# A change to a kernel

A Trainium2 kernel in Tile for eight cores. Each change is traced through the code before it is run; then its result is given, and at the end why.

## The inputs

From the reference program:

~~~python
D_MODEL = 2048
BATCH = 1
SEQ = 512
DEPTH = 1
MIX_WIDTH = D_MODEL
DIFF_WIDTH = MIX_WIDTH // 2
MLA_WIDTH = MIX_WIDTH - DIFF_WIDTH
DH_DIFF = 64
DV_DIFF = 2 * DH_DIFF
H_DIFF = DIFF_WIDTH // DV_DIFF
QK_NOPE = 128
QK_ROPE = 64
QK_HEAD = QK_NOPE + QK_ROPE
V_MLA = 128
H_MLA = MLA_WIDTH // V_MLA
Q_LORA = 512
KV_LORA = 256
ROPE_THETA = 10000.0
D_FF = ((8 * D_MODEL + 3 * 256 - 1) // (3 * 256)) * 256
REL_BUCKETS = 32
REL_MAX_DIST = 128
Q_BLOCK = 128
EPS = 1e-6
Q_DIFF_COLS = H_DIFF * 2 * DH_DIFF
K_DIFF_COLS = H_DIFF * 2 * DH_DIFF
V_DIFF_COLS = H_DIFF * DV_DIFF
IN_COLS = Q_DIFF_COLS + K_DIFF_COLS + V_DIFF_COLS + Q_LORA + KV_LORA + QK_ROPE
kernel_name = "hybrid_diffattn_mla_adaln_encoder"
_drawn_inputs = setup_float32
def setup_float32(seed: int = 0) -> dict:
    key = jax.random.key(0)
    ks = jax.random.split(key, 24)
    f32 = jnp.float32
    L = DEPTH
    def w(k, shape, fan_in, scale=1.0):
        return jax.random.normal(k, shape, f32) * (scale * fan_in ** -0.5)
    def gain(k, shape):
        return 1.0 + 0.02 * jax.random.normal(k, shape, f32)
    return {
        "x": jax.random.normal(ks[0], (BATCH, SEQ, D_MODEL), f32),
        "c": jax.random.normal(ks[1], (BATCH, D_MODEL), f32),
        "rel_bias": 0.5 * jax.random.normal(ks[2], (REL_BUCKETS, H_DIFF), f32),
        "w_ada": w(ks[3], (L, D_MODEL, 6 * D_MODEL), D_MODEL, 0.5),
        "b_ada": 0.1 * jax.random.normal(ks[4], (L, 6 * D_MODEL), f32),
        "g_norm1": gain(ks[5], (L, D_MODEL)),
        "w_in": w(ks[6], (L, D_MODEL, IN_COLS), D_MODEL),
        "g_q_diff": gain(ks[7], (L, DH_DIFF)),
        "g_k_diff": gain(ks[8], (L, DH_DIFF)),
        "lambda_vecs": 0.1 * jax.random.normal(ks[9], (L, 4, DH_DIFF), f32),
        "g_subln": gain(ks[10], (L, DV_DIFF)),
        "g_q_a": gain(ks[11], (L, Q_LORA)),
        "w_q_b": w(ks[12], (L, Q_LORA, H_MLA * QK_HEAD), Q_LORA),
        "g_kv_a": gain(ks[13], (L, KV_LORA)),
        "w_kv_b": w(ks[14], (L, KV_LORA, H_MLA * (QK_NOPE + V_MLA)), KV_LORA),
        "g_q_mla": gain(ks[15], (L, QK_HEAD)),
        "g_k_mla": gain(ks[16], (L, QK_HEAD)),
        "w_out": w(ks[17], (L, MIX_WIDTH, D_MODEL), MIX_WIDTH),
        "g_norm2": gain(ks[18], (L, D_MODEL)),
        "w_gate": w(ks[19], (L, D_MODEL, D_FF), D_MODEL),
        "w_up": w(ks[20], (L, D_MODEL, D_FF), D_MODEL),
        "w_down": w(ks[21], (L, D_FF, D_MODEL), D_FF),
    }
def setup_float32(seed=0):
    import zlib
    import numpy as np
    out = dict(_drawn_inputs(seed))
    spreads = {}
    factors = {'rel_bias': 3.503,
     'g_norm1': 8.0,
     'g_q_diff': 8.0,
     'g_k_diff': 8.0,
     'lambda_vecs': 8.0,
     'g_subln': 24.239,
     'g_q_a': 8.0,
     'w_q_b': 3.462,
     'g_kv_a': 8.0,
     'g_q_mla': 8.0,
     'g_k_mla': 8.0,
     'g_norm2': 8.0}
    for name, (base, spread) in spreads.items():
        noise = np.random.default_rng([zlib.crc32(name.encode()), seed]).standard_normal(out[name].shape)
        drawn = base * np.exp(spread * noise) if base else spread * noise
        out[name] = __import__('jax').numpy.asarray(drawn.astype(out[name].dtype))
    for name, factor in factors.items():
        out[name] = (out[name] * factor).astype(out[name].dtype)
    return out
def setup_inputs():
    return {k: jnp.asarray(v).astype(jnp.bfloat16) for k, v in setup_float32(0).items()}
~~~

## The kernel

This version passes the check below. Parts that the changes do not touch are left out, as marked.

~~~python
import math
import numpy as np
import ml_dtypes
from concourse import mybir
import concourse.bass as bass
from concourse.expressions import smin
AF = mybir.ActivationFunctionType
ALU = mybir.AluOpType
AX = mybir.AxisListType
BF = mybir.dt.bfloat16
F32 = mybir.dt.float32
FH = mybir.dt.float16
G = [list(range(8))]
EPS = 1e-6
S, D, FF = 512, 2048, 5632
FC = FF // 8
BUCKET_STEPS = [1, 2, 3, 4, 5, 6, 7, 8, 12, 16, 23, 32, 46, 64, 91]
SYNC = mybir.DependencyInfo(mybir.DependencyClass.Sync, mybir.DependencyReason.DATA)
def input_shard_spec():
    e8 = ("core_a", "core_b", "hbm")
    return {
        "rel_bias": (None, e8),
# ... lines 23 to 34 left out
    ident = np.eye(128)
    blk = (p[:, None] // 64 == p[None, :] // 64).astype(np.float64)
# ... lines 37 to 52 left out
def kernel(tc, ins, outs):
# ... lines 54 to 59 left out
    d_f = nc.dram_tensor("k_f", [1, 1024], BF)
    KB = 1024
    from contextlib import ExitStack
    es = ExitStack()
    big = es.enter_context(tc.sbuf_pool(name="big", bufs=1))
    per = es.enter_context(tc.sbuf_pool(name="per", bufs=1))
    psum = es.enter_context(tc.psum_pool(name="psum", bufs=8))
    def B(shape, dt, off, name):
        return big.tile(shape, dt, name=name, offset=off)
    def P(shape, dt, name):
        return per.tile(shape, dt, name=name)
    def PS(shape, name, dt=F32):
        return psum.tile(shape, dt, name=name, tag="b")
    lat_g = B([128, 8, 512], FH, 0, "lat_g")
    at_gd = B([128, 8, 512], BF, 8 * KB, "at_gd")
    at_gm = B([128, 8, 512], BF, 16 * KB, "at_gm")
    A0 = 80 * KB
# ... lines 77 to 79 left out
    wq = B([128, 16, 128], BF, A0 + 36 * KB, "wq")
    wk = B([128, 16, 128], BF, A0 + 40 * KB, "wk")
    wv = B([128, 16, 128], BF, A0 + 44 * KB, "wv")
    ada_off = [A0 + 48 * KB, A0 + 56 * KB, A0 + 64 * KB, 72 * KB]
    cb = P([128, 768], BF, "cb")
    ident, blk, ones, perm, dup, flip = [cb[:, i * 128:(i + 1) * 128] for i in range(6)]
# ... lines 86 to 91 left out
    AB = P([128, 2], F32, "AB")
# ... lines 93 to 104 left out
    mega = es.enter_context(ExitStack())
    att = mega.enter_context(tc.sbuf_pool(name="att", bufs=1))
    def T(shape, dt, name, tag=None, bufs=None):
        return att.tile(shape, dt, name=name, tag=tag or name, bufs=bufs)
    rot = {}
    def RT(shape, dt, name, base, size, n):
        c = rot.get(name, 0)
        rot[name] = c + 1
        return B(shape, dt, base + size * (c % n), f"{name}_{c}")
    dma_hist = []
    def paced(out_, in_, depth=3):
        d = nc.sync.dma_start(out=out_, in_=in_)
        if len(dma_hist) >= depth:
            tc.add_manual_dep(d.ins, dma_hist[-depth].ins.name, SYNC, reason="pace")
        dma_hist.append(d)
    def load(out_, in_):
        nc.sync.dma_start(out=out_, in_=in_)
    smalls = []
    ET = mybir.EngineType
    order = es.enter_context(ExitStack())
    order.enter_context(tc.manual_schedule(engines={ET.SP}))
    CE = {ET.PE, ET.Activation, ET.DVE}
    front = ExitStack()
    front.enter_context(tc.manual_schedule(engines=CE))
    nc.scalar.add_instruction(mybir.InstLoadActFuncSet(name=nc.get_next_instruction_name(), act_func_set_id=6, ins=[], outs=[]))
    rowsA = T([32, 128], BF, "rowsA")
    rowsB = T([13, 128], BF, "rowsB")
    load(rowsA[0:16, :], ins["c"][0].rearrange("(a b) -> a b", b=128))
    load(x_sb[:, 0, :], ins["x"][0, 0:128, :])
    load(cb[:], d_cb[:, :])
    for t in range(1, 4):
        dma_hist.append(nc.sync.dma_start(out=x_sb[:, t, :], in_=ins["x"][0, t * 128:(t + 1) * 128, :]))
    pid = nc.sync.partition_id()
    mod0 = ins["w_ada"][0]
    win = ins["w_in"][0]
    loff = smin(pid * 128, 704)
    ada = {}
    def load_ada(m, slot, parts=4):
        tl = B([128, 16, 256], BF, ada_off[slot], f"ada{m}")
        ada[m] = tl
        n = 16 // parts
        for h in range(parts):
            paced(tl[:, h * n:(h + 1) * n, :],
                  mod0[h * n * 128:(h + 1) * n * 128, bass.ds(pid * 256 + m * 2048, 256)].rearrange("(t p) c -> p t c", p=128))
    def load_win(tl, base, hs=(0, 4, 8, 12)):
        for h in hs:
            if smalls:
                load(*smalls.pop(0))
            paced(tl[:, h:h + 4, :], win[h * 128:(h + 4) * 128, bass.ds(base, 128)].rearrange("(t p) c -> p t c", p=128))
    wqb = T([128, 4, 192], FH, "wqb")
    wqs = T([128, 4, 128], FH, "wqs")
    wkv = T([128, 2, 256], FH, "wkv")
    oh = T([32, 1024], BF, "oh")
    relb = T([32, 1], BF, "relb")
    lam_in = T([128, 256], BF, "lam_in")
    xsl = T([128, 4, 256], BF, "xsl")
    bview = ins["b_ada"].rearrange("o (m c) -> (o m) c", m=6)
    for j in range(2):
        load(rowsA[16 + 6 * j:22 + 6 * j, :], bview[:, bass.ds(pid * 256 + j * 128, 128)])
    load(rowsA[28:30, :], ins["g_norm1"].rearrange("o (a b) -> (o a) b", b=128))
    load(rowsA[30:32, :], ins["g_norm2"].rearrange("o (a b) -> (o a) b", b=128))
    load_ada(1, 0)
    load(oh[:], d_oh[:, :])
    load(relb[:], ins["rel_bias"][:, :])
    load_win(wl, loff + 3072)
    load_ada(0, 1)
    epsb = P([128, 1], F32, "epsb")
    nc.vector.memset(epsb[:], EPS)
    nc.vector.memset(rowsB[:], 0.0)
    nc.gpsimd.memset(onesF[:], 1.0)
    def rsqrt(dst, src, scale, post=0.0, eps=EPS):
        nc.scalar.activation(dst, src, AF.Ln, scale=scale, bias=eps)
        nc.scalar.activation(dst, dst, AF.Exp, scale=-0.5, bias=post)
    ss = T([128, 4], F32, "ss")
    rs = T([128, 4], F32, "rs")
    def sumsq(eng, t, c0, c1, dst):
        jk = B([128, c1 - c0], BF, 24 * KB + 4 * KB * t + 2 * c0, f"junk{t}_{c0}")
        src = x_sb[:, t, c0:c1]
        if eng == 0:
            nc.scalar.activation(jk[:], src, AF.Square, accum_out=dst)
        else:
            nc.vector.tensor_tensor_reduce(out=jk[:], in0=src, in1=src, scale=1.0, scalar=0.0,
                                           op0=ALU.mult, op1=ALU.add, accum_out=dst)
    cact = T([16, 128], FH, "cact")
    cT = P([128, 16], FH, "cT")
    ce = T([16, 128], F32, "ce")
    nc.scalar.activation(ce[:], rowsA[0:16, :], AF.Exp, scale=-1.0)
    nc.vector.tensor_scalar(out=ce[:], in0=ce[:], scalar1=1.0, scalar2=None, op0=ALU.add)
    nc.vector.reciprocal(ce[:], ce[:])
    nc.vector.tensor_tensor(out=cact[:], in0=rowsA[0:16, :], in1=ce[:], op=ALU.mult)
    nc.vector.tensor_copy(identH[:], ident)
    nc.vector.tensor_copy(identF[:], ident)
    pc = PS([128, 16], "pc", FH)
    nc.tensor.transpose(pc[:], cact[:], identH[0:16, 0:16])
    nc.vector.tensor_copy(cT[:], pc[:])
    pts = {}
    hB = hT[:].bitcast(BF)
    def trans(t):
        for h in range(2):
            pt = PS([128, 8, 128], f"pt{t}{h}", BF)
            pts[t, h] = pt
            for k in range(8):
                kk = h * 8 + k
                nc.tensor.transpose(pt[:, k, :], x_sb[:, t, kk * 128:(kk + 1) * 128], ident)
    def ev(t):
        for h in range(2):
            dst = hB[:, h * 8:(h + 1) * 8, t * 128:(t + 1) * 128]
            if h == 0:
                nc.scalar.copy(dst, pts[t, h][:])
            else:
                nc.vector.tensor_copy(dst, pts[t, h][:])
# ... lines 216 to 226 left out
    pa = PS([128, 32], "pa", BF)
    nc.tensor.transpose(pa[:], rowsA[:], ident[0:32, 0:32])
    nc.vector.tensor_copy(colA[:], pa[:])
    bcol = lambda m: colA[:, 16 + m:28:6]
    mv_hook, anchor = [], []
    def matvec(m):
        pm = PS([128, 2], f"pm{m}")
        for j in range(2):
            for k in range(16):
                i_ = nc.tensor.matmul(pm[:, j:j + 1], ada[m][:, k, j * 128:(j + 1) * 128], cT[:, k:k + 1], start=k == 0, stop=k == 15)
                if mv_hook:
                    mv_hook[0](i_)
        return pm
    def modcol(m, dst):
        nc.vector.tensor_tensor(out=dst, in0=matvec(m)[:], in1=bcol(m), op=ALU.add)
    b1g = T([128, 2], F32, "b1g")
    def modscale(m, g, dst):
        nc.vector.scalar_tensor_tensor(out=b1g[:], in0=bcol(m), scalar=1.0, in1=g, op0=ALU.add, op1=ALU.mult)
        pm = matvec(m)
        nc.vector.tensor_tensor(out=dst, in0=pm[:], in1=g, op=ALU.mult)
        nc.vector.tensor_tensor(out=dst, in0=dst, in1=b1g[:], op=ALU.add)
    modscale(1, colA[:, 28:30], AB[:, 0:2])
    pwm = PS([128, 512], "pwm")
    for _ in range(6):
        nc.tensor.matmul(pwm[:], ident, cb[:, 0:512], start=True, stop=True)
    frow = T([1, 1024], BF, "frow")
    for h in range(2):
        pf = PS([1, 512], f"pf{h}")
        nc.tensor.matmul(pf[:], relb[:], oh[:, h * 512:(h + 1) * 512], start=True, stop=True)
        nc.scalar.copy(frow[:, h * 512:(h + 1) * 512], pf[:])
    def small(out_, in_):
        smalls.append((out_, in_))
    small(rowsB[0:4, :], ins["g_q_a"].rearrange("o (a b) -> (o a) b", b=128))
    small(rowsB[4:6, :], ins["g_kv_a"].rearrange("o (a b) -> (o a) b", b=128))
    row = lambda n, a, b, r, off=0: small(rowsB[r:r + 1, off:off + b - a], ins[n][:, a:b])
    for base, nm in ((6, "g_q_mla"), (8, "g_k_mla")):
        row(nm, 0, 128, base)
        row(nm, 128, 192, base + 1, 64)
    row("g_q_diff", 0, 64, 10, 64)
    row("g_k_diff", 0, 64, 11, 64)
    row("g_subln", 0, 128, 12)
    load_win(wk, pid * 128 + 1024)
    smalls.insert(0, (d_f[:, :], frow[:]))
    tfl = T([128, 896], BF, "tfl")
    smalls.insert(5, (tfl[:], bass.AP(d_f, 0, [[1, 128], [1, 896]])))
    load_win(wq, pid * 128)
    load_win(wv, pid * 128 + 2048)
    paced(wqb[:].bitcast(BF), ins["w_q_b"][0].rearrange("(t p) c -> p t c", p=128))
    paced(wkv[:].bitcast(BF), ins["w_kv_b"][0].rearrange("(t p) c -> p t c", p=128))
    paced(cs[:], d_cs[:, :])
    load(lam_in[:], ins["lambda_vecs"].rearrange("o a b -> o (a b)").to_broadcast([128, 256]))
    paced(xsl[:], ins["x"][0, :, bass.ds(pid * 256, 256)].rearrange("(t p) c -> p t c", p=128))
    load_ada(4, 2)
    b2b = P([128, 8, 2], FH, "b2b")
    xA = P([128, 2, 512], F32, "xA")
    gA = P([128, 2], F32, "gA")
    wmh = []
    def fw(f, k):
        if f == 10:
            return wmh[0][:, k, :]
        i = f // 2
        if i < 2:
            return wgu[f % 2, 0][:, k, i * 128:(i + 1) * 128]
        return wgu[f % 2, 1][:, k, (i - 2) * 128:(i - 1) * 128]
    def ffn_bias(f0, f1):
        pbf = PS([128, f1 - f0], f"pbf{f0}")
        for f in range(f0, f1):
            for k in range(16):
                i_ = nc.tensor.matmul(pbf[:, f - f0:f - f0 + 1], fw(f, k), b2b[:, k // 2, k % 2:k % 2 + 1], start=k == 0, stop=k == 15)
                if mv_hook:
                    mv_hook[0](i_)
        nc.vector.tensor_copy(biasg[:, f0:f1], pbf[:])
    wgu = {}
    rg = dict(replica_groups=G)
    with tc.collective(shared_outs=[Ag[:], B1g[:], lat_g[:], at_gd[:], at_gm[:], B2g[:]], sems=6, **rg) as cc:
        def gather(sem, dst, src, pat="R p f -> S p R f"):
            n = cc.remote_dma_broadcast_einops(dst, src, remote_sem=cc.sems[sem], repeat=pat)
            cc.wait_inc(cc.sems[sem], n, acquire=[dst])
        gather(0, Ag[:], AB[:, 0:2])
        prs_ = PS([128, 512], "prs")
        def rs_row(t):
            dr = T([128, 128], FH, "dr", bufs=4)
            nc.vector.tensor_scalar(out=dr[:], in0=ident, scalar1=rs[:, t:t + 1], scalar2=None, op0=ALU.mult)
            drs.append(dr)
        drs = []
        for k in range(16):
            if k in (8, 12):
                rs_row((k - 8) // 2)
                rs_row((k - 8) // 2 + 1)
            nc.vector.tensor_scalar(out=hT[:, k, :], in0=hB[:, k, :], scalar1=Ag[:, k // 2, k % 2:k % 2 + 1], scalar2=None, op0=ALU.mult)
        def proj(w, p, k0, k1):
            for k in range(k0, k1):
                nc.tensor.matmul(p[:], w[:, k, :], hT[:, k, :], start=k == 0, stop=k == 15)
        pl = PS([128, 512], "pl")
        proj(wl, pl, 0, 16)
        for t in range(4):
            nc.tensor.matmul(prs_[:, t * 128:(t + 1) * 128], ones, drs[t][:], start=True, stop=True)
        rsb = T([128, 512], F32, "rsb")
        nc.scalar.copy(rsb[:], prs_[:])
        B1 = T([128, 2], FH, "B1")
        modcol(0, B1[:])
        gather(5, B1g[:], B1[:])
        bsb = T([128, 4], F32, "bsb")
        def unscale(p, name):
            t_ = RT([128, 512], F32, "un", A0 + 12 * KB, 2 * KB, 2)
            nc.vector.tensor_tensor(out=t_[:], in0=p[:], in1=rsb[:], op=ALU.mult)
            return t_
        def bias(w, i):
            pb_ = PS([128, 1], f"pb{i}")
            for k in range(16):
                nc.tensor.matmul(pb_[:], w[:, k, :], B1g[:, k // 2, k % 2:k % 2 + 1], start=k == 0, stop=k == 15)
            nc.vector.tensor_copy(bsb[:, i:i + 1], pb_[:])
            return bsb[:, i:i + 1]
        pk = PS([128, 512], "pk")
        proj(wk, pk, 0, 8)
        lat = T([128, 512], FH, "lat")
        bl = bias(wl, 0)
        tl = unscale(pl, "l")
        nc.scalar.activation(lat[:], tl[:], AF.Identity, bias=bl)
        gather(1, lat_g[:], lat[:])
        proj(wk, pk, 8, 16)
        bk = bias(wk, 1)
        def rstd_bc(p, n):
            r = RT([128, 512], F32, "rbc", A0, 2 * KB, 3)
            rsqrt(r[:], p[:], 1.0 / n, eps=epsb[:])
            return r
        def square(p, b, name):
            sq = T([128, 512], BF, "sq_" + name, tag="sq", bufs=3)
            nc.scalar.activation(sq[:], p[:], AF.Square, bias=b)
            return sq
        def stat(sq, m, n):
            pst = PS([128, 512], "pst")
            nc.tensor.matmul(pst[:], m, sq[:], start=True, stop=True)
            return rstd_bc(pst, n)
        tk = unscale(pk, "k")
        sqk_ = square(tk, bk, "k")
        pq = PS([128, 512], "pq")
        proj(wq, pq, 0, 10)
        rk_ = stat(sqk_, blk, 64)
        kT = T([128, 512], FH, "kT")
        nc.vector.scalar_tensor_tensor(out=kT[:], in0=tk[:], scalar=bk, in1=rk_[:], op0=ALU.add, op1=ALU.mult)
        proj(wq, pq, 10, 16)
        bq = bias(wq, 2)
        tq = unscale(pq, "q")
        sqq_ = square(tq, bq, "q")
        pb = PS([128, 13], "pb", BF)
        nc.tensor.transpose(pb[:], rowsB[:], ident[0:13, 0:13])
        nc.vector.tensor_copy(colB[:], pb[:])
        cpe = T([128, 2], BF, "cpe")
        cdf = T([128, 2], BF, "cdf")
        nc.vector.tensor_copy(cpe[:], pb[:, 7:10:2])
        nc.vector.tensor_copy(cdf[:], pb[:, 10:12])
        pv = PS([128, 512], "pv")
        proj(wv, pv, 0, 4)
        pe2 = PS([128, 4], "pe2")
        nc.tensor.matmul(pe2[:, 0:2], perm, cpe[:], start=True, stop=True)
        nc.tensor.matmul(pe2[:, 2:4], dup, cdf[:], start=True, stop=True)
        nc.vector.tensor_copy(colB[:, 7:10:2], pe2[:, 0:2])
        nc.vector.tensor_copy(colB[:, 10:12], pe2[:, 2:4])
        gqk, csub = T([128, 1], F32, "gqk"), T([128, 1], F32, "csub")
        nc.vector.tensor_tensor(out=gqk[:], in0=colB[:, 10:11], in1=colB[:, 11:12], op=ALU.mult)
        nc.vector.tensor_scalar(out=gqk[:], in0=gqk[:], scalar1=-0.125, scalar2=None, op0=ALU.mult)
        nc.vector.tensor_scalar(out=kT[:], in0=kT[:], scalar1=gqk[:], scalar2=None, op0=ALU.mult)
        nc.vector.tensor_scalar(out=csub[:], in0=colB[:, 12:13], scalar1=0.8, scalar2=None, op0=ALU.mult)
        nc.vector.tensor_scalar(out=colB[:, 6:8], in0=colB[:, 6:8], scalar1=2.0 ** -6, scalar2=None, op0=ALU.mult)
        for k in range(4):
            nc.gpsimd.tensor_scalar(out=wqb[:, k, :], in0=wqb[:, k, :].bitcast(BF), scalar1=colB[:, k:k + 1], scalar2=0.0, op0=ALU.mult, op1=ALU.add)
        for k in range(2):
            nc.gpsimd.tensor_scalar(out=wkv[:, k, :], in0=wkv[:, k, :].bitcast(BF), scalar1=colB[:, 4 + k:5 + k], scalar2=0.0, op0=ALU.mult, op1=ALU.add)
        nc.gpsimd.tensor_copy(wqs[:, :, 0:64], wqb[:, :, 128:192])
        nc.gpsimd.tensor_copy(wqs[:, :, 64:96], wqb[:, :, 160:192])
        nc.gpsimd.tensor_copy(wqs[:, :, 96:128], wqb[:, :, 128:160])
        proj(wv, pv, 4, 6)
        rq_ = stat(sqq_, blk, 64)
        qT = T([128, 512], FH, "qT")
        nc.vector.scalar_tensor_tensor(out=qT[:], in0=tq[:], scalar=bq, in1=rq_[:], op0=ALU.add, op1=ALU.mult)
        proj(wv, pv, 6, 16)
        bv = bias(wv, 3)
        vT = T([128, 512], BF, "vT")
        tv = unscale(pv, "v")
        nc.scalar.activation(vT[:], tv[:], AF.Identity, bias=bv)
        tb = T([128, 896], BF, "tb")
        for h in range(2):
            pf = PS([128, 448], f"pg{h}")
            nc.tensor.matmul(pf[:], flip, tfl[:, h * 448:(h + 1) * 448], start=True, stop=True)
            nc.scalar.copy(tb[:, h * 448:(h + 1) * 448], pf[:])
        load_ada(2, 0)
        load_ada(3, 1)
        wo = B([128, 16, 256], BF, 72 * KB, "wo")
        for h in range(0, 16, 4):
            paced(wo[:, h:h + 4, :], ins["w_out"][0, h * 128:(h + 4) * 128, :].rearrange("(t p) c -> p t c", p=128))
        for b, (c0, c1) in enumerate(((0, 256), (256, 704))):
            for n, nm in enumerate(("w_gate", "w_up")):
                w_ = B([128, 16, c1 - c0], BF, ([24, 40][b] + n * (c1 - c0) // 32) * KB, f"w{n}{b}")
                wgu[n, b] = w_
                st = 4 - 2 * b
                for h in range(0, 16, st):
                    paced(w_[:, h:h + st, :], ins[nm][0, h * 128:(h + st) * 128, c0:c1].rearrange("(t p) c -> p t c", p=128))
        st_ = {}
        def dlog(i):
            prs = []
            sm = T([128, 2], F32, "smd", bufs=3)
            pls = []
            for c in range(2):
                pl_ = PS([128, 512], "plg")
                r0 = c * 64
                nc.tensor.matmul(pl_[:], qT[r0:r0 + 64, i * 128:(i + 1) * 128], kT[r0:r0 + 64, :], start=True, stop=True)
                pls.append(pl_)
            for c in range(2):
                pl_ = pls[c]
                nm = T([128, 1], F32, "nm", bufs=4)
                o0 = 384 - 128 * i
                nc.vector.tensor_tensor_reduce(out=pl_[:], in0=pl_[:], in1=tb[:, o0:o0 + 512], scale=1.0, scalar=3.0e38,
                                               op0=ALU.add, op1=ALU.min, accum_out=nm[:])
                pr = RT([128, 512], BF, "pr", A0 + 24 * KB, KB, 5)
                nc.scalar.activation(pr[:], pl_[:], AF.Exp, scale=-1.0, bias=nm[:], accum_out=sm[:, c:c + 1])
                prs.append(pr)
            rc = T([128, 2], F32, "rcd", bufs=3)
            nc.vector.reciprocal(rc[:], sm[:])
            nc.vector.tensor_tensor(out=rc[:, 1:2], in0=rc[:, 1:2], in1=nlam[:], op=ALU.mult)
            dgs = []
            for c in range(2):
                dg = T([128, 128], BF, "dg", bufs=6)
                nc.vector.tensor_scalar(out=dg[:], in0=ident, scalar1=rc[:, c:c + 1], scalar2=None, op0=ALU.mult)
                dgs.append(dg)
            st_[i] = list(zip(prs, dgs))
        def att_t(i, parts, po, v):
            aT = RT([128, 4, 128], BF, "aT", A0 + 29 * KB, KB, 3)
            pT = PS([128, 4, 128], "pT")
            for kt in range(4):
                for n, (pr, dg) in enumerate(parts):
                    nc.tensor.matmul(pT[:, kt, :], pr[:, kt * 128:(kt + 1) * 128], dg[:],
                                     start=n == 0, stop=n == len(parts) - 1)
            if i % 2:
                nc.scalar.copy(aT[:], pT[:])
            else:
                nc.vector.tensor_copy(aT[:], pT[:])
            def pv_():
                for kt in range(4):
                    nc.tensor.matmul(po[:, i * 128:(i + 1) * 128], v[:, kt, :], aT[:, kt, :], start=kt == 0, stop=kt == 3)
            return pv_
        lj = T([128, 64], F32, "lj", bufs=2)
        lj2 = T([128, 64], F32, "lj", bufs=2)
        ls = T([128, 2], F32, "ls")
        def lam():
            nc.vector.tensor_tensor_reduce(out=lj[:], in0=lam_in[:, 0:64], in1=lam_in[:, 64:128], scale=1.0, scalar=0.0,
                                           op0=ALU.mult, op1=ALU.add, accum_out=ls[:, 0:1])
            nc.vector.tensor_tensor_reduce(out=lj2[:], in0=lam_in[:, 128:192], in1=lam_in[:, 192:256], scale=1.0, scalar=0.0,
                                           op0=ALU.mult, op1=ALU.add, accum_out=ls[:, 1:2])
            nc.scalar.activation(ls[:], ls[:], AF.Exp)
            nc.vector.tensor_tensor(out=nlam[:], in0=ls[:, 1:2], in1=ls[:, 0:1], op=ALU.subtract)
            nc.vector.tensor_scalar(out=nlam[:], in0=nlam[:], scalar1=0.2, scalar2=None, op0=ALU.subtract)
        lam()
        front.close()
        dlog(0)
        pvt = PS([128, 4, 128], "pvt", BF)
        for i in range(4):
            nc.tensor.transpose(pvt[:, i, :], vT[:, i * 128:(i + 1) * 128], ident)
        vd = T([128, 4, 128], BF, "vd")
        nc.scalar.copy(vd[:], pvt[:])
        sqv = B([128, 2, 512], BF, A0 + 10 * KB, "sqv")
        sqc = B([128, 4, 512], BF, A0 + 6 * KB, "sqc")
        nc.gpsimd.tensor_tensor(out=sqv[:], in0=lat_g[:, 4:6, :], in1=lat_g[:, 4:6, :], op=ALU.mult)
        nc.gpsimd.tensor_tensor(out=sqc[:], in0=lat_g[:, 0:4, :], in1=lat_g[:, 0:4, :], op=ALU.mult)
        pzk = PS([128, 512], "pzk")
        for k in range(2):
            nc.tensor.matmul(pzk[:], wkv[:, k, 0:128], lat_g[:, 4 + k, :], start=k == 0, stop=k == 1)
        pst2 = PS([128, 512], "pst")
        for k in range(2):
            nc.tensor.matmul(pst2[:], ones, sqv[:, k, :], start=k == 0, stop=k == 1)
        r1 = rstd_bc(pst2, 256)
        kn = B([128, 512], FH, A0 + 18 * KB, "kn")
        nc.vector.tensor_tensor(out=kn[:], in0=pzk[:], in1=r1[:], op=ALU.mult)
        pkp = PS([128, 512], "pkp")
        nc.tensor.matmul(pkp[:], perm, lat_g[:, 6, :], start=True, stop=True)
        sqkp = B([64, 512], BF, A0 + 15 * KB, "sqkp")
        nc.scalar.activation(sqkp[:], pkp[0:64, :], AF.Square)
        kr = B([128, 512], FH, A0 + 19 * KB, "kr")
        nc.vector.scalar_tensor_tensor(out=kr[:], in0=pkp[:], scalar=colB[:, 9:10], in1=cs[:], op0=ALU.mult, op1=ALU.mult)
        dlog(1)
        po = PS([128, 512], "po")
        pz = [PS([128, 512], "pzn"), PS([128, 512], "pzp")]
        for k in range(4):
            nc.tensor.matmul(pz[0][:], wqb[:, k, 0:128], lat_g[:, k, :], start=k == 0, stop=k == 3)
        pv_ = att_t(0, st_[0], po, vd)
        for k in range(4):
            nc.tensor.matmul(pz[1][:], wqs[:, k, :], lat_g[:, k, :], start=k == 0, stop=k == 3)
        sqn = B([128, 512], BF, A0 + 12 * KB, "sqn")
        sqp = B([64, 512], BF, A0 + 13 * KB, "sqp")
        nc.scalar.activation(sqn[:], pz[0][:], AF.Square)
        nc.scalar.activation(sqp[:], pz[1][0:64, :], AF.Square)
        qn = B([128, 512], FH, A0 + 16 * KB, "qn")
        qp = B([128, 512], FH, A0 + 17 * KB, "qp")
        nc.scalar.mul(qn[:], pz[0][:], colB[:, 6:7])
        nc.vector.scalar_tensor_tensor(out=qp[:], in0=pz[1][:], scalar=colB[:, 7:8], in1=cs[:], op0=ALU.mult, op1=ALU.mult)
        pv_()
        dlog(2)
        sqk = B([128, 512], BF, A0 + 14 * KB, "sqk")
        nc.vector.tensor_tensor(out=sqk[:], in0=kn[:], in1=kn[:], op=ALU.mult)
        pst3 = PS([128, 512], "pst")
        nc.tensor.matmul(pst3[:], ones, sqk[:], start=True, stop=False)
        nc.tensor.matmul(pst3[:], ones[0:64, :], sqkp[:], start=False, stop=True)
        rk = rstd_bc(pst3, 192)
        pkd = PS([128, 512], "pkd")
        nc.tensor.matmul(pkd[:], dup, kr[:], start=True, stop=True)
        knT = B([128, 512], FH, A0 + 20 * KB, "knT")
        kpT = B([128, 512], FH, A0 + 21 * KB, "kpT")
        nc.vector.scalar_tensor_tensor(out=knT[:], in0=kn[:], scalar=colB[:, 8:9], in1=rk[:], op0=ALU.mult, op1=ALU.mult)
        nc.vector.tensor_tensor(out=kpT[:], in0=pkd[:], in1=rk[:], op=ALU.mult)
        pv_ = att_t(1, st_[1], po, vd)
        pss = PS([128, 3, 4], "pss")
        o1 = ones[:, 0:1]
        for i in range(4):
# ... lines 540 to 544 left out
            for k in range(2):
                nc.tensor.matmul(pss[:, 2, i:i + 1], sqv[:, k, sl], o1, start=k == 0, stop=k == 1)
        u1 = T([128, 4], F32, "u1")
        rq = T([128, 4], F32, "rq")
        rvp = T([128, 4], F32, "rvp")
        nc.vector.tensor_scalar(out=u1[:], in0=pss[:, 1, :], scalar1=192.0 * EPS / 512.0, scalar2=192.0 * EPS * EPS, op0=ALU.mult, op1=ALU.add)
        nc.vector.tensor_tensor(out=u1[:], in0=pss[:, 0, :], in1=u1[:], op=ALU.add)
        nc.scalar.activation(rq[:], u1[:], AF.Ln, scale=2.0 ** -12)
        nc.scalar.activation(rq[:], rq[:], AF.Exp, scale=-0.5)
        rsqrt(rvp[:], pss[:, 2, :], 1.0 / 256, eps=epsb[:])
        pv_()
        dlog(3)
        pvm = PS([128, 4, 128], "pvm")
        for i in range(4):
            for k in range(2):
                nc.tensor.matmul(pvm[:, i, :], lat_g[:, 4 + k, i * 128:(i + 1) * 128], wkv[:, k, 128:256], start=k == 0, stop=k == 1)
        vm = B([128, 4, 128], BF, A0 + 23 * KB, "vm")
        for i in range(4):
            nc.scalar.mul(vm[:, i, :], pvm[:, i, :], rvp[:, i:i + 1])
        pv_ = att_t(2, st_[2], po, vd)
        sm_ = {}
        def mlog(i):
            sl = slice(i * 128, (i + 1) * 128)
            pl_ = PS([128, 512], "plg")
            anchor.insert(0, nc.tensor.matmul(pl_[:], qn[:, sl], knT[:], start=True, stop=False))
            nc.tensor.matmul(pl_[:], qp[:, sl], kpT[:], start=False, stop=True)
            nm = T([128, 1], F32, "nm", bufs=4)
            nc.vector.tensor_reduce(out=nm[:], in_=pl_[:], axis=AX.X, op=ALU.max, negate=True)
            nc.vector.tensor_tensor(out=nm[:], in0=nm[:], in1=rq[:, i:i + 1], op=ALU.mult)
            pr = RT([128, 512], BF, "pr", A0 + 24 * KB, KB, 5)
            sm = T([128, 1], F32, "smm", bufs=2)
            nc.scalar.activation(pr[:], pl_[:], AF.Exp, scale=rq[:, i:i + 1], bias=nm[:], accum_out=sm[:])
            rc = T([128, 1], F32, "rcm", bufs=2)
            nc.vector.reciprocal(rc[:], sm[:])
            dg = T([128, 128], BF, "dg", bufs=6)
            nc.vector.tensor_scalar(out=dg[:], in0=ident, scalar1=rc[:], scalar2=None, op0=ALU.mult)
            sm_[i] = [(pr, dg)]
        pv_()
        mlog(0)
        pv_ = att_t(3, st_[3], po, vd)
        mlog(1)
        NS = mybir.DependencyInfo(mybir.DependencyClass.NoSync, mybir.DependencyReason.DATA)
        def late(i):
            tc.add_manual_dep(i.ins, anchor[0].ins.name, NS, reason="order")
        mv_hook.append(late)
        modscale(4, colA[:, 30:32], A2[:])
        modcol(2, gt1[:])
        nc.vector.tensor_tensor(out=gA[:], in0=gt1[:], in1=A2[:], op=ALU.mult)
        modcol(3, B2[:])
        for j in range(2):
            px = PS([128, 4, 128], f"px{j}", BF)
            for t in range(4):
                late(nc.tensor.transpose(px[:, t, :], xsl[:, t, j * 128:(j + 1) * 128], ident))
            nc.scalar.copy(xTs[:, j, :], px[:].rearrange("p a b -> p (a b)"))
            nc.vector.tensor_scalar(out=xA[:, j, :], in0=px[:].rearrange("p a b -> p (a b)"), scalar1=A2[:, j:j + 1], scalar2=None, op0=ALU.mult)
        mv_hook.clear()
        gather(4, B2g[:], B2[:])
        nc.vector.tensor_copy(b2b[:], B2g[:])
        pv_()
        sqo = square(po, 0.0, "o")
        ro = stat(sqo, ones, 128)
        od = T([128, 512], BF, "od")
        nc.vector.scalar_tensor_tensor(out=od[:], in0=po[:], scalar=csub[:], in1=ro[:], op0=ALU.mult, op1=ALU.mult)
        gather(2, at_gd[:], od[:])
        pom = PS([128, 512], "pom")
        pv0 = att_t(0, sm_[0], pom, vm)
        mlog(2)
        pv0()
        pv1 = att_t(1, sm_[1], pom, vm)
        mlog(3)
        pv1()
        pv2 = att_t(2, sm_[2], pom, vm)
        pv2()
        pv3 = att_t(3, sm_[3], pom, vm)
        pv3()
        mv_hook.append(late)
        ffn_bias(0, 4)
        mv_hook.clear()
        om = B([128, 512], BF, A0 + 22 * KB, "om")
        nc.scalar.copy(om[:], pom[:])
        gather(3, at_gm[:], om[:])
        back = es.enter_context(ExitStack())
        back.enter_context(tc.manual_schedule(engines=CE))
        pw = [PS([128, 512], f"pw{j}") for j in range(2)]
        for src, base in ((at_gd, 0), (at_gm, 8)):
            for j in range(2):
                for h in range(8):
                    nc.tensor.matmul(pw[j][:], wo[:, base + h, j * 128:(j + 1) * 128], src[:, h, :],
                                     start=base + h == 0, stop=base + h == 15)
    dgf = [P([128, 128], F32, f"dgf{j}") for j in range(2)]
    def gt2_bc():
        modcol(5, gt2[:])
        pgb = PS([128, 256], "pgb")
        for j in range(2):
            nc.vector.tensor_scalar(out=dgf[j][:], in0=identF[:], scalar1=gt2[:, j:j + 1], scalar2=None, op0=ALU.mult)
            nc.tensor.matmul(pgb[:, j * 128:(j + 1) * 128], onesF[:], dgf[j][:], start=True, stop=True)
        nc.scalar.copy(gbc[:], pgb[:])
    mega.close()
    wdp = es.enter_context(tc.sbuf_pool(name="wdp", bufs=1, reuse_waits="tile"))
    wd = wdp.tile([128, 8, 5, 256], BF, name="wd")
    wdm = wdp.tile([128, 8, 256], BF, name="wdm")
# ... lines 646 to 650 left out
    FO = dict(gt=(0, 2, 2), sil=(4, 2, 2), R2=(8, 2, 1), ut=(10, 2, 2), actl=(14, 1, 5), u=(0, 1, 2), sq1=(2, 1, 2),
              st=(4, 1, 1), actm=(72, 1, 1), xr=(19, 4, 1), o1=(77, 1, 2), ob=(79, 0.5, 2))
    def F(shape, dt, name, tag=None, bufs=None):
        o, n, b = FO[tag or name]
        return RT(shape, dt, tag or name, int(o * KB), int(n * KB), b)
    with tc.collective(shared_outs=[t[:] for t in act_g + [actm_g] + u_g + out_g + [st_g]], sems=13, **rg) as cc:
        def gather(sem, dst, src, pat="R p f -> S p R f"):
            n = cc.remote_dma_broadcast_einops(dst, src, remote_sem=cc.sems[sem], repeat=pat)
            cc.wait_inc(cc.sems[sem], n, acquire=[dst])
# ... lines 660 to 682 left out
        for d in dma_hist[n0:n0 + 3]:
            tc.add_manual_dep(d.ins, trig.ins.name, SYNC, reason="pace")
# ... lines 685 to 693 left out
        def make_r2():
            p = PS([128, 512], "pr2")
            nc.tensor.matmul(p[:], ones[0:8, :], st_g[:], start=True, stop=True)
            rsqrt(R2[:], p[:], 1.0 / D, eps=epsb[:])
        actl = [F([128, 512], BF, f"actl{j}", tag="actl") for j in range(5)]
        actm = F([128, 256], BF, "actm")
        def mm(p, f, j):
            for r in range(8):
                nc.tensor.matmul(p[:], fw(f, 2 * r + j), u_g[j][:, r, :], start=(r == 0 and j == 0), stop=(r == 7 and j == 1))
        def evac(pg, pu, i):
            gt = F([128, 512], F32, "gt", bufs=2)
            sl_ = F([128, 512], F32, "sil", bufs=2)
            ut = F([128, 512], F32, "ut", bufs=2)
            nc.vector.tensor_tensor(out=gt[:], in0=pg[:], in1=R2[:], op=ALU.mult)
            nc.scalar.activation(sl_[:], gt[:], AF.Silu, bias=biasg[:, 2 * i:2 * i + 1])
            nc.vector.tensor_tensor(out=ut[:], in0=pu[:], in1=R2[:], op=ALU.mult)
            nc.vector.scalar_tensor_tensor(out=actl[i][:], in0=ut[:], scalar=biasg[:, 2 * i + 1:2 * i + 2], in1=sl_[:],
                                           op0=ALU.add, op1=ALU.mult)
            gather(3 + i, act_g[i][:], actl[i][:])
# ... lines 713 to 743 left out
        def down(t, js):
            for j in js:
                if j < 5:
                    for r in range(8):
                        nc.tensor.matmul(pd[t][:], act_g[j][:, r, t * 128:(t + 1) * 128], wd[:, r, j, :], start=(j == 0 and r == 0), stop=False)
                else:
                    h = t // 2
                    for r in range(8):
                        nc.tensor.matmul(pd[t][:], actm_g[h * 64:(h + 1) * 64, r, (t % 2) * 128:(t % 2 + 1) * 128], wdm[h * 64:(h + 1) * 64, r, :],
                                         start=False, stop=r == 7)
# ... lines 754 to 768 left out
~~~

## The check

Each version is built for the chip and then run in the instruction-level simulator with its race detector on. The run must end, and the outputs must be finite and agree with the reference within bounds. A version can fail by a data race, a semaphore race, a deadlock, NaN or inf, wrong values, a read of memory that it has not written, or a refusal by the build. The simulator fills memory that was never written with NaN and refuses most reads of bytes that still belong to an earlier tile. Tile gives a tile its slot at its first write; tiles of one tag take their slots in the order in which the code first writes them, while other ready work may be reordered; a deadlock over slots is found when the kernel is built.

## Change 1, to the kernel above

~~~diff
--- before.py
+++ after.py
@@ -129,6 +129,7 @@
     nc.scalar.add_instruction(mybir.InstLoadActFuncSet(name=nc.get_next_instruction_name(), act_func_set_id=6, ins=[], outs=[]))
     rowsA = T([32, 128], BF, "rowsA")
     rowsB = T([13, 128], BF, "rowsB")
+    nc.vector.memset(rowsB[:], 0.0)
     load(rowsA[0:16, :], ins["c"][0].rearrange("(a b) -> a b", b=128))
     load(x_sb[:, 0, :], ins["x"][0, 0:128, :])
     load(cb[:], d_cb[:, :])
@@ -144,6 +145,8 @@
         ada[m] = tl
         n = 16 // parts
         for h in range(parts):
+            if smalls:
+                load(*smalls.pop(0))
             paced(tl[:, h * n:(h + 1) * n, :],
                   mod0[h * n * 128:(h + 1) * n * 128, bass.ds(pid * 256 + m * 2048, 256)].rearrange("(t p) c -> p t c", p=128))
     def load_win(tl, base, hs=(0, 4, 8, 12)):
@@ -154,7 +157,7 @@
     wqb = T([128, 4, 192], FH, "wqb")
     wqs = T([128, 4, 128], FH, "wqs")
     wkv = T([128, 2, 256], FH, "wkv")
-    oh = T([32, 1024], BF, "oh")
+    oh = B([32, 1024], BF, A0 + 72 * KB, "oh")
     relb = T([32, 1], BF, "relb")
     lam_in = T([128, 256], BF, "lam_in")
     xsl = T([128, 4, 256], BF, "xsl")
@@ -166,11 +169,21 @@
     load_ada(1, 0)
     load(oh[:], d_oh[:, :])
     load(relb[:], ins["rel_bias"][:, :])
+    def small(out_, in_):
+        smalls.append((out_, in_))
+    small(rowsB[0:4, :], ins["g_q_a"].rearrange("o (a b) -> (o a) b", b=128))
+    small(rowsB[4:6, :], ins["g_kv_a"].rearrange("o (a b) -> (o a) b", b=128))
+    row = lambda n, a, b, r, off=0: small(rowsB[r:r + 1, off:off + b - a], ins[n][:, a:b])
+    for base, nm in ((6, "g_q_mla"), (8, "g_k_mla")):
+        row(nm, 0, 128, base)
+        row(nm, 128, 192, base + 1, 64)
+    row("g_q_diff", 0, 64, 10, 64)
+    row("g_k_diff", 0, 64, 11, 64)
+    row("g_subln", 0, 128, 12)
     load_win(wl, loff + 3072)
     load_ada(0, 1)
     epsb = P([128, 1], F32, "epsb")
     nc.vector.memset(epsb[:], EPS)
-    nc.vector.memset(rowsB[:], 0.0)
     nc.gpsimd.memset(onesF[:], 1.0)
     def rsqrt(dst, src, scale, post=0.0, eps=EPS):
         nc.scalar.activation(dst, src, AF.Ln, scale=scale, bias=eps)
@@ -249,31 +262,21 @@
     pwm = PS([128, 512], "pwm")
     for _ in range(6):
         nc.tensor.matmul(pwm[:], ident, cb[:, 0:512], start=True, stop=True)
-    frow = T([1, 1024], BF, "frow")
+    frow = B([1, 1024], BF, A0 + 74 * KB, "frow")
     for h in range(2):
         pf = PS([1, 512], f"pf{h}")
         nc.tensor.matmul(pf[:], relb[:], oh[:, h * 512:(h + 1) * 512], start=True, stop=True)
         nc.scalar.copy(frow[:, h * 512:(h + 1) * 512], pf[:])
-    def small(out_, in_):
-        smalls.append((out_, in_))
-    small(rowsB[0:4, :], ins["g_q_a"].rearrange("o (a b) -> (o a) b", b=128))
-    small(rowsB[4:6, :], ins["g_kv_a"].rearrange("o (a b) -> (o a) b", b=128))
-    row = lambda n, a, b, r, off=0: small(rowsB[r:r + 1, off:off + b - a], ins[n][:, a:b])
-    for base, nm in ((6, "g_q_mla"), (8, "g_k_mla")):
-        row(nm, 0, 128, base)
-        row(nm, 128, 192, base + 1, 64)
-    row("g_q_diff", 0, 64, 10, 64)
-    row("g_k_diff", 0, 64, 11, 64)
-    row("g_subln", 0, 128, 12)
+    smalls.append((d_f[:, :], frow[:]))
     load_win(wk, pid * 128 + 1024)
-    smalls.insert(0, (d_f[:, :], frow[:]))
     tfl = T([128, 896], BF, "tfl")
-    smalls.insert(5, (tfl[:], bass.AP(d_f, 0, [[1, 128], [1, 896]])))
-    load_win(wq, pid * 128)
-    load_win(wv, pid * 128 + 2048)
+    load_win(wq, pid * 128, (0, 4))
+    smalls.append((tfl[:], bass.AP(d_f, 0, [[1, 128], [1, 896]])))
+    load_win(wq, pid * 128, (8, 12))
     paced(wqb[:].bitcast(BF), ins["w_q_b"][0].rearrange("(t p) c -> p t c", p=128))
     paced(wkv[:].bitcast(BF), ins["w_kv_b"][0].rearrange("(t p) c -> p t c", p=128))
     paced(cs[:], d_cs[:, :])
+    load_win(wv, pid * 128 + 2048)
     load(lam_in[:], ins["lambda_vecs"].rearrange("o a b -> o (a b)").to_broadcast([128, 256]))
     paced(xsl[:], ins["x"][0, :, bass.ds(pid * 256, 256)].rearrange("(t p) c -> p t c", p=128))
     load_ada(4, 2)
@@ -328,7 +331,7 @@
         gather(5, B1g[:], B1[:])
         bsb = T([128, 4], F32, "bsb")
         def unscale(p, name):
-            t_ = RT([128, 512], F32, "un", A0 + 12 * KB, 2 * KB, 2)
+            t_ = T([128, 512], F32, "un_" + name, tag="un", bufs=2)
             nc.vector.tensor_tensor(out=t_[:], in0=p[:], in1=rsb[:], op=ALU.mult)
             return t_
         def bias(w, i):
@@ -360,15 +363,6 @@
             return rstd_bc(pst, n)
         tk = unscale(pk, "k")
         sqk_ = square(tk, bk, "k")
-        pq = PS([128, 512], "pq")
-        proj(wq, pq, 0, 10)
-        rk_ = stat(sqk_, blk, 64)
-        kT = T([128, 512], FH, "kT")
-        nc.vector.scalar_tensor_tensor(out=kT[:], in0=tk[:], scalar=bk, in1=rk_[:], op0=ALU.add, op1=ALU.mult)
-        proj(wq, pq, 10, 16)
-        bq = bias(wq, 2)
-        tq = unscale(pq, "q")
-        sqq_ = square(tq, bq, "q")
         pb = PS([128, 13], "pb", BF)
         nc.tensor.transpose(pb[:], rowsB[:], ident[0:13, 0:13])
         nc.vector.tensor_copy(colB[:], pb[:])
@@ -376,8 +370,8 @@
         cdf = T([128, 2], BF, "cdf")
         nc.vector.tensor_copy(cpe[:], pb[:, 7:10:2])
         nc.vector.tensor_copy(cdf[:], pb[:, 10:12])
-        pv = PS([128, 512], "pv")
-        proj(wv, pv, 0, 4)
+        pq = PS([128, 512], "pq")
+        proj(wq, pq, 0, 4)
         pe2 = PS([128, 4], "pe2")
         nc.tensor.matmul(pe2[:, 0:2], perm, cpe[:], start=True, stop=True)
         nc.tensor.matmul(pe2[:, 2:4], dup, cdf[:], start=True, stop=True)
@@ -386,7 +380,6 @@
         gqk, csub = T([128, 1], F32, "gqk"), T([128, 1], F32, "csub")
         nc.vector.tensor_tensor(out=gqk[:], in0=colB[:, 10:11], in1=colB[:, 11:12], op=ALU.mult)
         nc.vector.tensor_scalar(out=gqk[:], in0=gqk[:], scalar1=-0.125, scalar2=None, op0=ALU.mult)
-        nc.vector.tensor_scalar(out=kT[:], in0=kT[:], scalar1=gqk[:], scalar2=None, op0=ALU.mult)
         nc.vector.tensor_scalar(out=csub[:], in0=colB[:, 12:13], scalar1=0.8, scalar2=None, op0=ALU.mult)
         nc.vector.tensor_scalar(out=colB[:, 6:8], in0=colB[:, 6:8], scalar1=2.0 ** -6, scalar2=None, op0=ALU.mult)
         for k in range(4):
@@ -396,15 +389,18 @@
         nc.gpsimd.tensor_copy(wqs[:, :, 0:64], wqb[:, :, 128:192])
         nc.gpsimd.tensor_copy(wqs[:, :, 64:96], wqb[:, :, 160:192])
         nc.gpsimd.tensor_copy(wqs[:, :, 96:128], wqb[:, :, 128:160])
-        proj(wv, pv, 4, 6)
+        proj(wq, pq, 4, 10)
+        rk_ = stat(sqk_, blk, 64)
+        kT = T([128, 512], FH, "kT")
+        nc.vector.scalar_tensor_tensor(out=kT[:], in0=tk[:], scalar=bk, in1=rk_[:], op0=ALU.add, op1=ALU.mult)
+        nc.vector.tensor_scalar(out=kT[:], in0=kT[:], scalar1=gqk[:], scalar2=None, op0=ALU.mult)
+        proj(wq, pq, 10, 16)
+        bq = bias(wq, 2)
+        tq = unscale(pq, "q")
+        sqq_ = square(tq, bq, "q")
         rq_ = stat(sqq_, blk, 64)
         qT = T([128, 512], FH, "qT")
         nc.vector.scalar_tensor_tensor(out=qT[:], in0=tq[:], scalar=bq, in1=rq_[:], op0=ALU.add, op1=ALU.mult)
-        proj(wv, pv, 6, 16)
-        bv = bias(wv, 3)
-        vT = T([128, 512], BF, "vT")
-        tv = unscale(pv, "v")
-        nc.scalar.activation(vT[:], tv[:], AF.Identity, bias=bv)
         tb = T([128, 896], BF, "tb")
         for h in range(2):
             pf = PS([128, 448], f"pg{h}")
@@ -438,7 +434,7 @@
                 o0 = 384 - 128 * i
                 nc.vector.tensor_tensor_reduce(out=pl_[:], in0=pl_[:], in1=tb[:, o0:o0 + 512], scale=1.0, scalar=3.0e38,
                                                op0=ALU.add, op1=ALU.min, accum_out=nm[:])
-                pr = RT([128, 512], BF, "pr", A0 + 24 * KB, KB, 5)
+                pr = RT([128, 512], BF, "pr", A0 + 36 * KB, KB, 5)
                 nc.scalar.activation(pr[:], pl_[:], AF.Exp, scale=-1.0, bias=nm[:], accum_out=sm[:, c:c + 1])
                 prs.append(pr)
             rc = T([128, 2], F32, "rcd", bufs=3)
@@ -451,7 +447,7 @@
                 dgs.append(dg)
             st_[i] = list(zip(prs, dgs))
         def att_t(i, parts, po, v):
-            aT = RT([128, 4, 128], BF, "aT", A0 + 29 * KB, KB, 3)
+            aT = RT([128, 4, 128], BF, "aT", A0 + 41 * KB, KB, 3)
             pT = PS([128, 4, 128], "pT")
             for kt in range(4):
                 for n, (pr, dg) in enumerate(parts):
@@ -478,15 +474,21 @@
             nc.vector.tensor_scalar(out=nlam[:], in0=nlam[:], scalar1=0.2, scalar2=None, op0=ALU.subtract)
         lam()
         front.close()
-        dlog(0)
-        pvt = PS([128, 4, 128], "pvt", BF)
-        for i in range(4):
-            nc.tensor.transpose(pvt[:, i, :], vT[:, i * 128:(i + 1) * 128], ident)
+        def vproj():
+            pv = PS([128, 512], "pv")
+            proj(wv, pv, 0, 16)
+            bv = bias(wv, 3)
+            vT = T([128, 512], BF, "vT")
+            tv = unscale(pv, "v")
+            nc.scalar.activation(vT[:], tv[:], AF.Identity, bias=bv)
+            pvt = PS([128, 4, 128], "pvt", BF)
+            for i in range(4):
+                nc.tensor.transpose(pvt[:, i, :], vT[:, i * 128:(i + 1) * 128], ident)
+            nc.scalar.copy(vd[:], pvt[:])
         vd = T([128, 4, 128], BF, "vd")
-        nc.scalar.copy(vd[:], pvt[:])
         sqv = B([128, 2, 512], BF, A0 + 10 * KB, "sqv")
         sqc = B([128, 4, 512], BF, A0 + 6 * KB, "sqc")
-        nc.gpsimd.tensor_tensor(out=sqv[:], in0=lat_g[:, 4:6, :], in1=lat_g[:, 4:6, :], op=ALU.mult)
+        nc.vector.tensor_tensor(out=sqv[:], in0=lat_g[:, 4:6, :], in1=lat_g[:, 4:6, :], op=ALU.mult)
         nc.gpsimd.tensor_tensor(out=sqc[:], in0=lat_g[:, 0:4, :], in1=lat_g[:, 0:4, :], op=ALU.mult)
         pzk = PS([128, 512], "pzk")
         for k in range(2):
@@ -495,15 +497,17 @@
         for k in range(2):
             nc.tensor.matmul(pst2[:], ones, sqv[:, k, :], start=k == 0, stop=k == 1)
         r1 = rstd_bc(pst2, 256)
-        kn = B([128, 512], FH, A0 + 18 * KB, "kn")
+        kn = B([128, 512], FH, A0 + 34 * KB, "kn")
         nc.vector.tensor_tensor(out=kn[:], in0=pzk[:], in1=r1[:], op=ALU.mult)
+        dlog(0)
         pkp = PS([128, 512], "pkp")
         nc.tensor.matmul(pkp[:], perm, lat_g[:, 6, :], start=True, stop=True)
         sqkp = B([64, 512], BF, A0 + 15 * KB, "sqkp")
         nc.scalar.activation(sqkp[:], pkp[0:64, :], AF.Square)
-        kr = B([128, 512], FH, A0 + 19 * KB, "kr")
+        kr = B([128, 512], FH, A0 + 35 * KB, "kr")
         nc.vector.scalar_tensor_tensor(out=kr[:], in0=pkp[:], scalar=colB[:, 9:10], in1=cs[:], op0=ALU.mult, op1=ALU.mult)
         dlog(1)
+        vproj()
         po = PS([128, 512], "po")
         pz = [PS([128, 512], "pzn"), PS([128, 512], "pzp")]
         for k in range(4):
@@ -515,8 +519,8 @@
         sqp = B([64, 512], BF, A0 + 13 * KB, "sqp")
         nc.scalar.activation(sqn[:], pz[0][:], AF.Square)
         nc.scalar.activation(sqp[:], pz[1][0:64, :], AF.Square)
-        qn = B([128, 512], FH, A0 + 16 * KB, "qn")
-        qp = B([128, 512], FH, A0 + 17 * KB, "qp")
+        qn = B([128, 512], FH, A0 + 32 * KB, "qn")
+        qp = B([128, 512], FH, A0 + 33 * KB, "qp")
         nc.scalar.mul(qn[:], pz[0][:], colB[:, 6:7])
         nc.vector.scalar_tensor_tensor(out=qp[:], in0=pz[1][:], scalar=colB[:, 7:8], in1=cs[:], op0=ALU.mult, op1=ALU.mult)
         pv_()
@@ -529,8 +533,8 @@
         rk = rstd_bc(pst3, 192)
         pkd = PS([128, 512], "pkd")
         nc.tensor.matmul(pkd[:], dup, kr[:], start=True, stop=True)
-        knT = B([128, 512], FH, A0 + 20 * KB, "knT")
-        kpT = B([128, 512], FH, A0 + 21 * KB, "kpT")
+        knT = B([128, 512], FH, A0 + 72 * KB, "knT")
+        kpT = B([128, 512], FH, A0 + 73 * KB, "kpT")
         nc.vector.scalar_tensor_tensor(out=knT[:], in0=kn[:], scalar=colB[:, 8:9], in1=rk[:], op0=ALU.mult, op1=ALU.mult)
         nc.vector.tensor_tensor(out=kpT[:], in0=pkd[:], in1=rk[:], op=ALU.mult)
         pv_ = att_t(1, st_[1], po, vd)
@@ -558,7 +562,7 @@
         for i in range(4):
             for k in range(2):
                 nc.tensor.matmul(pvm[:, i, :], lat_g[:, 4 + k, i * 128:(i + 1) * 128], wkv[:, k, 128:256], start=k == 0, stop=k == 1)
-        vm = B([128, 4, 128], BF, A0 + 23 * KB, "vm")
+        vm = B([128, 4, 128], BF, A0 + 75 * KB, "vm")
         for i in range(4):
             nc.scalar.mul(vm[:, i, :], pvm[:, i, :], rvp[:, i:i + 1])
         pv_ = att_t(2, st_[2], po, vd)
@@ -571,7 +575,7 @@
             nm = T([128, 1], F32, "nm", bufs=4)
             nc.vector.tensor_reduce(out=nm[:], in_=pl_[:], axis=AX.X, op=ALU.max, negate=True)
             nc.vector.tensor_tensor(out=nm[:], in0=nm[:], in1=rq[:, i:i + 1], op=ALU.mult)
-            pr = RT([128, 512], BF, "pr", A0 + 24 * KB, KB, 5)
+            pr = RT([128, 512], BF, "pr", A0 + 36 * KB, KB, 5)
             sm = T([128, 1], F32, "smm", bufs=2)
             nc.scalar.activation(pr[:], pl_[:], AF.Exp, scale=rq[:, i:i + 1], bias=nm[:], accum_out=sm[:])
             rc = T([128, 1], F32, "rcm", bufs=2)
@@ -620,7 +624,7 @@
         mv_hook.append(late)
         ffn_bias(0, 4)
         mv_hook.clear()
-        om = B([128, 512], BF, A0 + 22 * KB, "om")
+        om = B([128, 512], BF, A0 + 74 * KB, "om")
         nc.scalar.copy(om[:], pom[:])
         gather(3, at_gm[:], om[:])
         back = es.enter_context(ExitStack())
~~~

### Trace

1. The hunks in order.
- `rowsB` memset (DVE) moves ahead of the first loads.
- `load_ada` now pops `smalls`.
- `oh` moves from pool `att` to `big`, A0+72..74 KB.
- The nine `small`/`row` entries are queued before `load_win(wl)`; `frow` moves to A0+74..76; the d_f store is appended; the tfl load is queued between the halves of `wq`; the `wv` load moves after `cs`.
- `un` moves from a `big` ring at A0+12 to `att` tag `un`, bufs=2.
- The q projection moves after the `pb` work; the k norm and the gqk scaling move later.
- The v projection leaves the front; `vproj()` after `dlog(1)` replaces it.
- `pr` moves to A0+36..41, `aT` to A0+41..44, `kn`/`kr` to A0+34/35, `qn`/`qp` to A0+32/33, `knT`/`kpT` to A0+72/73, `om`/`vm` to A0+74/75.
- `sqv` moves from GpSimd to DVE; `dlog(0)` moves after `kn`.

2. `rowsB` and the queue. Does every row arrive after the memset and before `pb`? The memset is traced before any entry of `smalls` exists, so Tile orders each row load behind it. Entries: g_q_a, g_kv_a, four MLA rows, g_q_diff, g_k_diff, g_subln, which is nine. `load_ada(1, 0)` runs first with an empty list. `load_win(wl)` pops four, the four trips of `load_ada(0, 1)` pop four, and g_subln remains. After `smalls.append((d_f[:, :], frow[:]))`, `load_win(wk)` pops g_subln at h=0 and the store at h=4. All are traced before `nc.tensor.transpose(pb[:], rowsB[:], ...)`. Unused cells, such as row 7 columns 0..63, keep the memset's zero.

3. `frow`, d_f and tfl. Is the store traced after both `scalar.copy` writes into `frow`? Yes, the append follows the loop. `load_win(wq, ..., (0, 4))` finds an empty list; tfl is appended; h=8 pops it, so the d_f read is issued after the d_f store, and the tracked DRAM dependency waits for its completion. The Trainium skill's DMA page says queue order would not be enough alone. At the end `smalls` is empty, so nothing is lost.

4. Can SP, in manual order, stall for ever at the d_f store? `frow` needs `relb`, `oh`, and the PE and ACT work in front of it: x, rowsA, cb and ada[1]. Those loads all precede the store on SP. The front's PE order has no read of wk before `pf`. The `paced` dependencies point only to earlier DMAs. No cycle forms.

5. `oh` and `frow` in `big`. `oh` is [32,1024] BF, 2048 bytes, at A0+72..74; `frow` is also 2048 bytes, at A0+74..76. The highest printed old tile is ada slot 2, A0+64 plus 16*256*2 = 8 KB, ending at A0+72, so there is no printed collision. Later `knT`/`kpT` (1 KB each) cover `oh`, last read by the `pf` matmuls; `om`/`vm` cover `frow`, last read by the d_f DMA. Each later write is traced after those reads, so the overlap dependency orders it.

6. Space. `att` loses 2048+2048 and gains 2*2048 for `un`. Net growth of `att` is 0. Lines declaring other `per` tiles are left out, so the total cannot be formed.

7. `un` with two slots: tl, tk, tq, tv. tq reuses tl's slot; tl's last reader, the `lat` activation, is earlier on ACT. tv reuses tk's slot; tk's last reader is the `kT` scalar_tensor_tensor, before `front.close()`. Neither release needs the newcomer.

8. Reordered k and q. Is `gqk` written before `kT` is scaled? It is computed from `colB[:, 10:12]` after the pe2 copies, and the new `tensor_scalar` on `kT` comes after `kT`'s write. `tk`, `bk` and `sqk_` exist before the `pb` block. `rbc` indexes stay k=0, q=1, r1=2, rk=3 (slot 0 again), ro=4. `kT`'s read of slot 0 is traced before rk's write.

9. PSUM, eight slots of tag b. New front order: pk, pb0, pb1, pb, pq, pe2, pst, pb2, pst, pg0, pg1. pq stays live across pe2, pst and pb2, but each of those is evacuated by DVE or ACT without needing a later slot. Afterwards come pzk, pst, two plg, pkp, two plg, pv, pb3, pvt, po, pzn, pT, pzp. pv is freed by tv, pvt by the copy into `vd`, the plg pairs by their Exp. Only po is long-lived. The pq group is interrupted by pe2, a different tile and so a different bank; its `has_written` bits survive.

10. `vproj` and live operands. Does any write land on `hT` or `wv` before it? The old places A0+16..24 and A0+24..32 were moved away, so the printed tiles traced before it are `sqc` A0+6..10, `sqv` 10..12, `sqkp` 15, `kn`/`kr` 34/35 and pr 36..40. `wv` is A0+44..48, and `aT` ends at 44. The declarations of `hT`, `x_sb` and `wl` are left out; whatever their offsets, an overlapping write traced later waits for earlier reads. The danger would be a new tile over `hT` written before `vproj` traces its read. The old pr, aT and qn span 16..32 being emptied and the old rbc at 0..6 written while `hT` was still to be read in the v projection place `hT` outside 0..6. `kn`/`kr` at 34/35 sit directly below `wq` at 36, where only a 16 KB `hT` running past 32 would reach. The printed lines do not show such an overlap.

11. The rings over dead weights. pr takes A0+36..41, covering `wq` (36..40) and 1 KB of `wk`. `bias(wk, 1)` and `bias(wq, 2)` are the last readers, both before `front.close()`. pr trips: dlog(0) takes slots 0 and 1, dlog(1) 2 and 3, dlog(2) 4 and 0; slot 0's reader, `att_t(0)`, is traced before dlog(2). `aT` has three slots; trip 3 reuses slot 0 after att_t(0)'s `pv_()`.

12. `vd` is allocated before the function is called and written inside `vproj()`, ahead of the first `pv_()`. `bv` reads `bsb[:, 3:4]`, written by `bias(wv, 3)`; `wv`'s load, though later on SP, is traced before the read.

13. `sqv` on DVE: two FH inputs from SBUF, both starting at partition 0, BF output, so the engine page's quadrant hazard does not arise. It waits for `lat_g`, acquired after `gather(1, ...)`; each peer sends `lat` before any such wait, so there is no cross-core cycle. `sqc` stays on GpSimd.

14. Weighing. Arithmetic is the same apart from the engine of `sqv`. The riskiest access is `proj(wv, pv, 0, 16)` reading `hT` after attention scratch has begun to be written; it is closed by the move of `kn`, `kr`, `qn`, `qp`, `pr` and `aT` to A0+32..44. What remains open is the unseen declarations. The forecast is that the check passes.

Verdict before the run: it passes the check (chance of passing: 83 in 100).

### Result

The version passed the check.

## Why change 1 passed

A near version deadlocked:

~~~text
concourse.bass_interp.DeadlockException: Deadlock detected!
Tile un_3_768 (needed by I-769, InstTensorTensor from kernel.py::335) is waiting for a slot of tag 'offset=96256 bytes=2048 bufs=1 align_bytes=32' of pool 'big' (bufs=1); live tiles on the bytes of that tag's free slots: sqkp_708.
If tiles on the same bytes must be live at the same time, give one of them other bytes, for example with offset= or a larger ring window.
Core 0, ins I-770, InstActivation from kernel.py::483 deadlocked waiting for instruction I-769, InstTensorTensor from kernel.py::335 to complete in instruction I-770
[cut]
~~~

From that version to this one (the hunks that bear on the fault; 13 others are left out):

~~~diff
--- before.py
+++ after.py
@@ -332,5 +332,5 @@
         bsb = T([128, 4], F32, "bsb")
         def unscale(p, name):
-            t_ = RT([128, 512], F32, "un", A0 + 12 * KB, 2 * KB, 2)
+            t_ = T([128, 512], F32, "un_" + name, tag="un", bufs=2)
             nc.vector.tensor_tensor(out=t_[:], in0=p[:], in1=rsb[:], op=ALU.mult)
             return t_
~~~

The riskiest point is `tv = unscale(pv, "v")`, because `vproj()` now comes after `sqkp` has been written. In the near version `unscale` used `RT([128, 512], F32, "un", A0 + 12 * KB, 2 * KB, 2)`. The fourth tile has c=3, slot 1, so it starts at A0+14 KB = 94 KB = 96256 bytes, the offset in the message, and covers A0+14..16. `sqkp` sits at A0+15..16, which is the live tile the message names.

`sqkp` is freed only after `nc.tensor.matmul(pst3[:], ones[0:64, :], sqkp[:], ...)`. The cycle likely closes through PSUM tag "b": `pst3` is first written after `pvt`, `pvt` needs `vT`, and `vT` needs the blocked `un_3`. The message names the two tiles but not this return path. The rule that one tag's tiles are first written in code order comes from the check's statement.

This version has `T([128, 512], F32, "un_" + name, tag="un", bufs=2)`. `tv` then takes `tk`'s slot, whose last reader is the `kT` `scalar_tensor_tensor`, before `front.close()`. No later tile has to be released first.

In the starting kernel the same ring was safe because the v projection came before `sqkp` was written.

The trace in hindsight. The forecast was right. Step 7 decided it: `tv` reuses `tk`'s freed slot. The trace never named `sqkp` against the old ring, and step 14 ranked `hT` as the main risk instead.

Step 9 is false in "pvt, po, pzn, pT, pzp": `po` is first written in `pv_()`, after `pzp`, so the order is pzn, pT, pzp, po.

Step 10 is false in "old rbc at 0..6 written while `hT` was still to be read": only the k and q tiles preceded the end of the v projection, A0+0..4; `r1` at A0+4..6 came later. Its list of earlier writes also omits the three `rbc` tiles at A0+0..6, `r1` among them.

Steps 6, 10 and 14 rested on left-out declarations. The pass settles that the space fits and, in the simulator, that `hT` is read intact; the chip is not run.

To carry over. When a computation is moved later past the first write of fixed-offset scratch, recompute which ring slot its tiles take and check that any live tile on those bytes can be released without waiting for that computation.
